# A change to a kernel

A Trainium2 kernel in raw Bass. Each change is traced through the code before it is run; then its result is given, and at the end why.

## The inputs

From the reference program:

~~~python
D_MODEL = 1024
BATCH = 1
SEQ = 256
DEPTH = 2
N_MIXERS = 2
N_META = 16
D_FF = 2816
CONV_WIDTH = 3
HEAD_DIM = 64
V_DIM = 2 * HEAD_DIM
N_HEADS = D_MODEL // (2 * HEAD_DIM)
ROT_DIM = HEAD_DIM // 4
ROPE_THETA = 500000.0
Q_BLOCK = 128
FRONT_PAD = Q_BLOCK - N_META
N_CONV_LAYERS = (DEPTH + N_MIXERS - 1) // N_MIXERS
N_ATTN_LAYERS = DEPTH // N_MIXERS
NORM_EPS = 1e-6
SUBLN_EPS = 1e-5
NEG_INF = -1e30
DEPTH_2 = 1
HEAD_DIM_2 = 128
DSA_HEADS = 4
MOBA_HEADS = 4
IDX_HEADS = 8
IDX_DIM = 64
DSA_TOPK_MAX = 256
MOBA_BLOCK = 256
MOBA_TOPK = 3
D_FF_2 = -(-8 * D_MODEL // 768) * 256
ROPE_THETA_2 = 10000.0
EPS = 1e-6
NEG = -1e30
DSA_Q_BLOCK = 128
MOBA_Q_BLOCK = 32
DSA_W = DSA_HEADS * HEAD_DIM_2
MOBA_W = MOBA_HEADS * HEAD_DIM_2
IN_SIZES = (DSA_W, DSA_W, DSA_W, IDX_HEADS * IDX_DIM, IDX_DIM, IDX_HEADS,
            MOBA_W, MOBA_W, MOBA_W, D_MODEL, D_MODEL)
IN_W = sum(IN_SIZES)
N_MOD = 6
_drawn_inputs = setup_inputs
def setup_inputs(seed=0):
    out = dict(first_inputs(seed))
    for name, value in second_inputs(seed + 1).items():
        if name != "x":
            out[name + "_2"] = value
    return out
def setup_inputs(seed=0):
    import zlib
    import numpy as np
    out = dict(_drawn_inputs(seed))
    spreads = {}
    factors = {'attn_subln_g': 4.648,
     'ln_ffn2': 3.121,
     'b_mod_2': 3.16,
     'g_mix_norm_2': 8.0,
     'g_ffn_norm_2': 6.875,
     'g_q_dsa_2': 8.0,
     'g_k_dsa_2': 8.0,
     'g_q_moba_2': 8.0,
     'g_k_moba_2': 8.0}
    for name, (base, spread) in spreads.items():
        noise = np.random.default_rng([zlib.crc32(name.encode()), seed]).standard_normal(out[name].shape)
        drawn = base * np.exp(spread * noise) if base else spread * noise
        out[name] = __import__('jax').numpy.asarray(drawn.astype(out[name].dtype))
    for name, factor in factors.items():
        out[name] = (out[name] * factor).astype(out[name].dtype)
    return out
~~~

## The kernel

This version passes the check below. Parts that the changes do not touch are left out, as marked.

~~~python
import math
from contextlib import ExitStack
import numpy as np
import concourse.bass as bass
from concourse import mybir
F32, F32R, BF16 = mybir.dt.float32, mybir.dt.float32r, mybir.dt.bfloat16
ACT = mybir.ActivationFunctionType
ALU = mybir.AluOpType
AX = mybir.AxisListType
P = 128
D = 1024
KT = D // P
SEQ, META = 256, 16
TOK = SEQ + META
# ... lines 15 to 27 left out
MOD_PARTS = 4
MOD_PER = MOD_UNITS // MOD_PARTS
V_LN = 0
V_CONV = V_LN + 96
V_BMOD = V_CONV + 24
V_GMIX = V_BMOD + 48
V_GFFN = V_GMIX + 8
# ... lines 35 to 38 left out
V_ALL = V_LAM + 4
C_ONES, C_IDENT, C_ROT1, C_ROT2, C_ROTI, C_COS1, C_SIN1, C_MASK = 0, 128, 256, 384, 512, 640, 912, 1184
C_ALL = C_MASK + TOK
class Stage:
    def __init__(self, plan, name, units, tiles, tokens, k_outer, quad_banks=False, tail=False):
        self.name, self.units, self.tiles, self.T = name, units, tiles, tokens
        self.u0, self.t0 = plan["u"], plan["t"]
# ... lines 46 to 74 left out
def build(nc, w_units, mod_units, x_in, vectors, constants, tables2, out):
    ctx = ExitStack()
    with ctx:
# ... lines 78 to 86 left out
        for layer in range(2):
            stage("gate_up", ("up", 2 * layer), 22, 44, TOK, False)
            stage("down", ("down", 2 * layer), 11, 8, TOK, True)
            if layer == 0:
                stage("conv_in", "conv_in", 12, 24, TOK, False)
                stage("proj", "conv_out", 4, 8, TOK, True)
                stage("gate_up", ("up", 1), 22, 44, TOK, False)
                stage("down", ("down", 1), 11, 8, TOK, True)
            else:
                stage("qkv", "qkv", 12, 24, TOK, False, True)
                stage("proj", "attn_out", 4, 8, SEQ, True)
                stage("gate_up", ("up", 3), 22, 44, SEQ, False)
                stage("down", ("down", 3), 11, 8, SEQ, True)
# ... lines 100 to 103 left out
        stage("gate_up", ("up", 4), 22, 44, SEQ, False)
        stage("down", ("down", 4), 11, 8, SEQ, True)
# ... lines 106 to 135 left out
        qkv2 = {n: at(n, i * 4 * KB, [P, 4, SEQ]) for i, n in enumerate(("q_a", "k_a"))}
# ... lines 137 to 173 left out
        vec = sb("vec", [P, V_ALL])
        g_out = sb("g_out", [P, 49])
        mod = sb("mod", [P, 48])
        gain2 = sb("gain2", [P, 16])
# ... lines 178 to 190 left out
        ps = ctx.enter_context(nc.psum_tensor("ps", [P, 8, 512], F32))
# ... lines 192 to 194 left out
        S = {n: sem(n) for n in (
            "hi_ready", "lo_ready", "weights_used", "tile_done", "tile_evicted",
            "x_hi_ready", "x_ready", "act_in_ready", "a_hi_ready", "a_ready", "silu_done",
            "sq_ready", "sq_used", "sumsq_ready", "stats_done", "std_ready", "rstd_columns", "rstd_spread", "rstd_kept", "f_ready",
            "h_ready", "full_ready", "head_columns", "head_spread",
            "silu_c_ready", "mod_used", "mod_psum", "mod_evicted", "setup_done", "lam_in", "lam_sums", "lam_exp",
# ... lines 201 to 204 left out
            "vec_chain")}
# ... lines 206 to 208 left out
            def up(self, name, k=1):
                self.n[name] = self.n.get(name, 0) + k
                return self.n[name]
# ... lines 212 to 218 left out
        def end_of(st):
            return st.u0 + st.units
# ... lines 221 to 231 left out
        def _(gp):
            gp.dma_start(h[:, :, :], x_in).then_inc(inputs_loaded, 16)
            gp.dma_start(vec[:, :], vectors).then_inc(inputs_loaded, 16)
# ... lines 235 to 242 left out
            gp.wait_ge(S["mod_evicted"], MOD_PARTS)
            gp.dma_start(tab[:, :, :], tables2).then_inc(tables_loaded, 16)
        @block.tensor
        def _(pe):
# ... lines 247 to 252 left out
            def wait_bank(st, t, shift=0):
# ... lines 254 to 259 left out
                pe.wait_ge(S["tile_evicted"], n + shift)
            def group(st, g, xs, i=0, x_base=None, bank_busy=None, between=None):
                for half in range(2):
                    u = st.u0 + 2 * g + half + (1 if st.name == "w_in" else 0)
                    pe.wait_ge(S["lo_ready"], u + 1 + 4 * i)
                    for kk in range(4):
                        k = 4 * half + kk
                        if x_base is not None:
                            pe.wait_ge(S["x_ready"], x_base + k + 1)
                        for m in range(GROUP):
                            t = st.t0 + GROUP * g + m + (4 if st.name == "w_in" else 0)
                            if k == 0:
                                wait_bank(st, t, 8 * i)
                                if bank_busy is not None:
# ... lines 274 to 278 left out
                        if between is not None:
                            for job in between.get(k, ()):
# ... lines 281 to 283 left out
            def k_outer(st, xs, a_base):
                for n in range(st.units):
                    u = st.u0 + n
# ... lines 287 to 304 left out
                return [0, P] if T == 2 * P else [0, P, T - P]
            def column_sums(T, bank):
                pe.wait_ge(S["sumsq_ready"], c.up("sumsq_ready"))
                for n, at_token in enumerate(starts(T)):
                    ins = pe.matmul(ps[:, bank, n:n + 1], sq_sum[:, at_token:at_token + P], ones[:, 0:1],
                                    start=True, stop=True)
                ins.then_inc(S["stats_done"], 1)
            def spread(T, bank):
                pe.wait_ge(S["rstd_columns"], c.up("rstd_columns"))
                for n, at_token in enumerate(starts(T)):
                    ins = pe.matmul(ps[:, bank, at_token:at_token + P], r_col[:, n:n + 1].broadcast_to([P, P]), ident,
                                    start=True, stop=True)
                ins.then_inc(S["rstd_spread"], 1)
            def stats(T, bank):
                column_sums(T, bank)
                spread(T, bank)
            def side_bank(st):
                return 7 if st.quad else st.bank(st.t0 + 7)
            def mod_bank(st):
                return 6 if st.quad else st.bank(st.t0 + 6)
            def mod_sums(part, bank):
                pe.wait_ge(S["mod_used"], MOD_PER * (part + 1))
                for n in range(2 * MOD_PER):
                    ins = pe.matmul(ps[:, bank, 288 + n:289 + n], mod_acc[:, n // 2, (n % 2) * P:(n % 2) * P + P],
                                    ones[:, 0:1], start=True, stop=True)
                ins.then_inc(S["mod_psum"], 1)
            def wait_side(part, m=None):
                if part is not None and m in (None, 2):
                    pe.wait_ge(S["mod_evicted"], part + 1)
                if m in (None, 3):
                    pe.wait_ge(S["rstd_kept"], c.now("rstd_kept"))
            def group_0(st, x_base, part=None):
                between = {KT - 2: [lambda: column_sums(st.T, side_bank(st))]}
                if part is not None:
                    between[3] = [lambda: mod_sums(part, mod_bank(st))]
                group(st, 0, (x_hi, x_lo), x_base=x_base, between=between)
            def first_groups(st, x_base, part=None):
                bank = side_bank(st)
                group_0(st, x_base, part)
                spread(st.T, bank)
                c.up("rstd_kept")
                group(st, 1, (x_hi, x_lo), bank_busy=lambda m: wait_side(part, m))
            def gate_up(n, x_base, part=None, deferred=True):
                st = stages["up", n]
                if deferred:
                    first_groups(st, x_base, part)
                else:
                    group(st, 0, (x_hi, x_lo), x_base=x_base)
                    group(st, 1, (x_hi, x_lo), bank_busy=lambda m: wait_side(part, m))
                with pe.Fori(0, 4) as i:
                    group(st, 2, (x_hi, x_lo), i)
                    group(st, 3, (x_hi, x_lo), i)
                group(st, 10, (x_hi, x_lo))
# ... lines 358 to 360 left out
            gate_up(0, 0)
            k_outer(stages["down", 0], (a_hi, a_lo), A0["up", 0])
            conv = stages["conv_in"]
            stats(TOK, side_bank(conv))
# ... lines 365 to 369 left out
            stats(TOK, side_bank(stages["up", 1]))
            gate_up(1, X0["up", 1])
            k_outer(stages["down", 1], (a_hi, a_lo), A0["up", 1])
            stats(TOK, side_bank(stages["up", 2]))
            gate_up(2, X0["up", 2], 1)
            k_outer(stages["down", 2], (a_hi, a_lo), A0["up", 2])
            qkv = stages["qkv"]
            stats(TOK, 7)
# ... lines 378 to 410 left out
            def turn_p(s):
# ... lines 412 to 414 left out
                for w, at_key in enumerate((0, META, META + P)[:s % 2 + 2]):
# ... lines 416 to 453 left out
            spread(TOK, 7)
            c.up("rstd_kept")
            group(qkv, 1, xs, between={
# ... lines 457 to 459 left out
            group(qkv, 2, xs, between={
# ... lines 461 to 466 left out
            group(qkv, 3, xs, between={
# ... lines 468 to 471 left out
            group(qkv, 4, xs, between={
# ... lines 473 to 478 left out
            group(qkv, 5, xs, between={
# ... lines 480 to 497 left out
                values(s)
            subln_sums(1)
            subln_spread(0)
            subln_spread(1)
            attn_out = stages["attn_out"]
            pe.wait_ge(S["act_in_ready"], I0["qkv"] + 4)
            k_outer(attn_out, (a_hi, a_lo), A0["qkv"])
            stats(SEQ, side_bank(stages["up", 3]))
            gate_up(3, X0["up", 3])
            k_outer(stages["down", 3], (a_hi, a_lo), A0["up", 3])
            w_in = stages["w_in"]
            stats(SEQ, 7)
            mod_sums(3, 6)
            stats(SEQ, 7)
            def small_group():
                u = w_in.u0
                pe.wait_ge(S["lo_ready"], u + 1)
                for k in range(KT):
                    pe.wait_ge(S["x_ready"], X0["w_in"] + k + 1)
                    for m in range(2):
                        if k == 0:
                            wait_bank(w_in, w_in.t0 + m)
                        ins = three_pass(ps[:, m, 0:SEQ], u % RING, (k * 2 + m) * P, x_hi[:, k, 0:SEQ],
                                         x_lo[:, k, 0:SEQ], k == 0, k == KT - 1)
                        if k == KT - 1:
                            ins.then_inc(S["tile_done"], 2)
            def rotate(matrix, src, tiles, bank):
                if tiles == 1:
# ... lines 526 to 595 left out
            pe.wait_ge(S["mod_evicted"], 4)
# ... lines 597 to 642 left out
            stats(SEQ, side_bank(stages["up", 4]))
            gate_up(4, X0["up", 4], deferred=False)
            k_outer(stages["down", 4], (a_hi, a_lo), A0["up", 4])
        @block.vector
        def _(dve):
            c = Count()
            nxt = [0]
            def chain(ins):
                ins.then_inc(S["vec_chain"], 1)
                dve.wait_ge(S["vec_chain"], c.up("vec_chain"))
# ... lines 653 to 656 left out
            def split_to(u_end):
                while nxt[0] < min(u_end, n_units):
                    low_part(nxt[0])
                    nxt[0] += 1
            def low_half(half):
                u, cols = nxt[0], slice(half * UNIT // 2, (half + 1) * UNIT // 2)
                if half == 0:
                    dve.wait_ge(S["hi_ready"], u + 1)
                ins = dve.tensor_tensor(w_lo[:, u % RING, cols], raw[:, u % RING, cols],
                                        w_hi[:, u % RING, cols].bitcast(F32), ALU.subtract)
                if half == 1:
                    ins.then_inc(S["lo_ready"], 1)
                    nxt[0] += 1
            def bcast(row, T, n=2):
                return row[:, 0:T].unsqueeze(1).broadcast_to([P, n, T])
            def gated_eviction(n, g, i=0):
# ... lines 673 to 679 left out
                if n < 4:
                    dve.tensor_tensor(gate, ps[:, b:b + 2, 0:T], bcast(rstd, T), ALU.mult).then_inc(S["tile_evicted"], 2)
                else:
                    dve.tensor_copy(gate, ps[:, b:b + 2, 0:T]).then_inc(S["tile_evicted"], 2)
                dve.wait_ge(S["tile_done"], t + 4 + 8 * i)
                if n < 4:
                    dve.tensor_tensor(up, ps[:, b + 2:b + 4, 0:T], bcast(rstd, T), ALU.mult).then_inc(S["tile_evicted"], 2)
                else:
                    dve.tensor_copy(up, ps[:, b + 2:b + 4, 0:T]).then_inc(S["tile_evicted"], 2)
                dve.wait_ge(S["tile_evicted"], st.evicted(t + 4) + 8 * i)
                dve.wait_ge(S["silu_done"], S0["up", n] + g + 1 + 2 * i)
                dve.tensor_tensor(up, gate, up, ALU.mult).then_inc(S["act_in_ready"], 1)
# ... lines 692 to 698 stand in the diff
                    gated_eviction(n, g)
                split_to(st.u0 + 9)
                with dve.Fori(0, 4) as i:
                    u = st.u0 + 9
                    gated_eviction(n, 2, i)
                    low_part(u, i)
                    low_part(u + 1, i)
                    gated_eviction(n, 3, i)
# ... lines 707 to 712 stand in the diff
                    dve.wait_ge(mod_loaded, 16 * (MOD_PER * part + n + 1))
                    if part == 0 and n == 0:
                        dve.wait_ge(S["silu_c_ready"], 1)
                    elif n == 0:
                        dve.wait_ge(S["mod_psum"], part)
                    acc = mod_acc[:, n, :]
                    chain(dve.tensor_scalar(acc, mod_w[:, 0, :], silu_c[:, 0:1], None, ALU.mult))
                    for j in range(1, 8):
                        ins = dve.scalar_tensor_tensor(acc, mod_w[:, j, :], silu_c[:, j:j + 1], acc, ALU.mult, ALU.add)
                        if j < 7:
                            chain(ins)
                    ins.then_inc(S["mod_used"], 1)
                    yield
            def mod_evict(part, bank):
                cols = slice(2 * MOD_PER * part, 2 * MOD_PER * (part + 1))
                dve.wait_ge(S["mod_psum"], part + 1)
# ... lines 729 to 741 stand in the diff
                dve.wait_ge(S["sq_ready"], c.now("sq_ready") + m + 1)
                first = sq[:, 0, 0:T] if m == 1 else sq_sum[:, 0:T]
                if m > 1:
                    dve.wait_ge(S["sq_used"], c.now("sq_used") + m - 1)
                dve.tensor_tensor(sq_sum[:, 0:T], first, sq[:, m % 2, 0:T], ALU.add)\
                   .then_inc(S["sq_used" if m < 7 else "sumsq_ready"], 1)
# ... lines 748 to 778 stand in the diff
                for m in range(8 + 2):
                    if update and m < 8:
                        if normed:
                            if m >= 2:
                                dve.wait_ge(S["h_ready"], n_h + m - 1)
                            dve.tensor_tensor(pair_a[:, m % 2, 0:T], f[:, m, 0:T], spread[:, 0:T], ALU.mult)\
                               .then_inc(S["vec_chain"], 1)
                            c.up("vec_chain")
                    k = m - 1
                    if update and 0 <= k < 8:
                        src = f[:, k, 0:T]
                        if normed:
                            src = pair_a[:, k % 2, 0:T]
                            dve.wait_ge(S["vec_chain"], n_v + k + 1)
                        dve.scalar_tensor_tensor(h[:, k, off:off + T], src, gain[:, k:k + 1], h[:, k, off:off + T],
                                                 ALU.mult, ALU.add).then_inc(S["h_ready"], 1)
                    k = m - 2
                    if k >= 0 and nx is not None:
                        if deferred:
                            dve.wait_ge(S["x_hi_ready"], c.up("x_hi_ready"))
                            dve.scalar_tensor_tensor(x_lo[:, k, 0:T], h[:, k, off:off + T], next_gain[:, k:k + 1],
                                                     x_hi[:, k, 0:T].bitcast(F32), ALU.mult, ALU.subtract)\
                               .then_inc(S["x_ready"], 1)
                        add_square(k, T)
                if update:
                    c.up("h_ready", 8)
                if nx is None:
                    return
# ... lines 807 to 812 stand in the diff
                        dve.tensor_tensor(f[:, m, 0:T], h[:, m, off:off + T], spread[:, 0:T], ALU.mult)\
                           .then_inc(S["vec_chain"], 1)
                        c.up("vec_chain")
                    k = m - 1
                    if 0 <= k < 8:
                        dve.wait_ge(S["vec_chain"], c.now("vec_chain") - (1 if m < 8 else 0))
                        dve.tensor_scalar(f[:, k, 0:T], f[:, k, 0:T], next_gain[:, k:k + 1], shift[:, k:k + 1],
                                          ALU.mult, ALU.add).then_inc(S["full_ready"], 1)
                    k = m - 2
                    if k >= 0:
                        dve.wait_ge(S["x_hi_ready"], c.up("x_hi_ready"))
# ... lines 824 to 836 stand in the diff
            def side_bank(st):
                return 7 if st.quad else st.bank(st.t0 + 7)
            dve.memset(eps[:, 0:1], EPS)
            dve.memset(eps[:, 1:2], SUBLN_EPS)
            dve.wait_ge(inputs_loaded, 48)
            for n in range(4):
                dve.tensor_scalar(g_out[:, 8 * n:8 * n + 8], ln(n // 2, 1 + 4 * (n % 2)), 0.5, None, ALU.mult)
            dve.tensor_scalar(g_out[:, 48:49], vec[:, V_SUB:V_SUB + 1], 1.0 - LAMBDA_INIT, None, ALU.mult)
            chain(dve.tensor_tensor(lam[:, 0:2], vec[:, V_LAM:V_LAM + 4:2], vec[:, V_LAM + 1:V_LAM + 4:2], ALU.mult))
            dve.wait_ge(mask_loaded, 16)
            dve.tensor_copy(ident_b[:, :], ident)
            dve.tensor_copy(mask[:, :], f[:, 0, :]).then_inc(S["lam_in"], 1)
            dve.wait_ge(S["lam_in"], 1)
# ... lines 850 to 860 stand in the diff
            for g in range(6):
                split_to(conv.u0 + 2 * g + 5)
                t = conv.t0 + GROUP * g
                b = t % 8
                if g < 4:
                    for q, dst in enumerate((pair_a, pair_b)):
                        dve.wait_ge(S["tile_done"], t + 2 + 2 * q)
                        dve.tensor_tensor(dst[:, :, :], ps[:, b + 2 * q:b + 2 * q + 2, 0:TOK], bcast(rstd, TOK),
                                          ALU.mult).then_inc(S["tile_evicted"], 2)
                    dve.wait_ge(S["tile_evicted"], conv.evicted(t + 4))
                    chain(dve.tensor_tensor(pair_a[:, :, :], pair_a[:, :, :], pair_b[:, :, :], ALU.mult))
                    taps = [V_CONV + 8 * j + 2 * g for j in range(3)]
                    for back in range(3):
                        for m in range(2):
                            y, w = f[:, 2 * g + m, back:TOK], vec[:, taps[2 - back] + m:taps[2 - back] + m + 1]
                            if back == 0:
                                ins = dve.tensor_scalar(y, pair_a[:, m, :], w, None, ALU.mult)
                            else:
                                ins = dve.scalar_tensor_tensor(y, pair_a[:, m, 0:TOK - back], w, y, ALU.mult, ALU.add)
                            if m == 0:
                                ins.then_inc(S["vec_chain"], 1)
                                c.up("vec_chain")
                            else:
                                chain(ins)
                else:
                    for q, dst in enumerate((pair_a, pair_b)):
# ... lines 887 to 890 left out
                            dve.wait_ge(S["a_ready"], A0["conv_in"] + 2 * q + 2)
                        dve.tensor_tensor(dst[:, :, :], ps[:, b + 2 * q:b + 2 * q + 2, 0:TOK], bcast(rstd, TOK),
                                          ALU.mult).then_inc(S["tile_evicted"], 2)
                        dve.wait_ge(S["tile_evicted"], conv.evicted(t + 2 + 2 * q))
                        dve.tensor_tensor(dst[:, :, :], dst[:, :, :], f[:, k:k + 2, :], ALU.mult)\
                           .then_inc(S["act_in_ready"], 1)
                    for q, src in enumerate((pair_a, pair_b)):
                        k = 4 * (g - 4) + 2 * q
                        dve.wait_ge(S["a_hi_ready"], E0["conv_in"] + 2 * (g - 4) + q + 1)
                        dve.tensor_tensor(a_lo[:, k:k + 2, :], src[:, :, :], a_hi[:, k:k + 2, :].bitcast(F32),
# ... lines 901 to 913 stand in the diff
            def evict4(st, g, dst, T, scaled):
                t = st.t0 + GROUP * g + (4 if st.name == "w_in" else 0)
                dve.wait_ge(S["tile_done"], t + 4)
                if scaled:
                    ins = dve.tensor_tensor(dst, ps[:, 0:4, 0:T], bcast(rstd, T, 4), ALU.mult)
                else:
                    ins = dve.tensor_copy(dst, ps[:, 0:4, 0:T])
                ins.then_inc(S["tile_evicted"], 4)
                dve.wait_ge(S["tile_evicted"], st.evicted(t + 4))
            def maxima(n, scale):
# ... lines 924 to 927 left out
                chain(dve.tensor_reduce(col[:, 0:2], ps[:, 4:6, 0:n], AX.X, ALU.max))
                dve.tensor_scalar(col[:, 2:4], col[:, 0:2], -scale, None, ALU.mult).then_inc(S["max_ready"], 1)
            def factors():
# ... lines 931 to 934 left out
                chain(dve.reciprocal(col[:, 6:8], col[:, 4:6]))
# ... lines 936 to 941 left out
            def combine(s):
                n = META + P * (s % 2 + 1)
                col = factors()
                chain(dve.tensor_scalar(col[:, 7:8], col[:, 7:8], lam[:, 5:6], None, ALU.mult))
                chain(dve.tensor_scalar(pair_a[:, 1, 0:n], pair_a[:, 1, 0:n], col[:, 7:8], None, ALU.mult))
                if s:
                    dve.wait_ge(S["p_turned"], s)
                dve.scalar_tensor_tensor(pair_b[:, 0, 0:n], pair_a[:, 0, 0:n], col[:, 6:7], pair_a[:, 1, 0:n],
                                         ALU.mult, ALU.subtract).then_inc(S["weights_ready"], 1)
                c.up("p_turned")
            def rope(g, m):
                x, turned = qk1[:, g % 2, m, :], f[:, 4 + m, :]
                dve.wait_ge(S["rotated"], c.up("rotated"))
                dve.tensor_tensor(turned, ps[:, 7, 0:TOK], sin1, ALU.mult).then_inc(S["rotation_read"], 1)
                dve.tensor_tensor(x, x, cos1, ALU.mult).then_inc(S["vec_chain"], 1)
                dve.wait_ge(S["rotation_read"], c.up("rotation_read"))
                dve.wait_ge(S["vec_chain"], c.up("vec_chain"))
                dve.tensor_tensor(x, x, turned, ALU.add).then_inc(S["qk_ready"], 1)
# ... lines 960 to 962 left out
            def subln(r):
                x = o1[:, 2 * r:2 * r + 2, :].rearrange("p a n -> p (a n)")
                dve.wait_ge(S["head_spread"], c.up("head_spread"))
                dve.scalar_tensor_tensor(x, x, g_out[:, 48:49], ps[:, 7, :], ALU.mult, ALU.mult)\
# ... lines 967 to 975 left out
            low_half(0)
            rope(0, 0)
            low_half(1)
            rope(0, 2)
            rope(0, 1)
            low_half(0)
            rope(0, 3)
            low_half(1)
            evict4(qkv, V_GROUP[0], v1_T[:, :, :], TOK, True)
            peak(0)
            low_half(0)
            combine(0)
            peak(1)
            low_half(1)
# ... lines 990 to 993 left out
            low_half(0)
            combine(3)
            low_half(1)
            evict_qk(1)
            low_half(0)
            rope(1, 0)
            low_half(1)
# ... lines 1001 to 1004 left out
            low_half(0)
            combine(4)
            peak(5)
            low_half(1)
            evict_qk(2)
            combine(5)
            low_half(0)
# ... lines 1012 to 1014 left out
            low_half(1)
# ... lines 1016 to 1019 left out
            low_half(0)
            rope(2, 3)
            low_half(1)
# ... lines 1023 to 1026 left out
            low_half(0)
            combine(8)
            peak(9)
            low_half(1)
# ... lines 1031 to 1035 left out
            low_half(0)
# ... lines 1037 to 1040 left out
            low_half(1)
# ... lines 1042 to 1046 left out
            combine(12)
            rope(3, 3)
            for s in range(13, 16):
                peak(s)
                if s < 15:
                    low_half(s - 13)
                combine(s)
            head_roots()
            for r in (2, 3):
                subln(r)
            for r in (2, 3):
# ... lines 1058 to 1065 stand in the diff
                cos, sin = tab[:, 2 * which, :], tab[:, 2 * which + 1, :]
                dve.wait_ge(S["rotated"], c.up("rotated"))
                if c.now("roped"):
                    dve.wait_ge(S["roped"], c.now("roped"))
                c.up("roped")
                if tiles == 1:
                    dve.tensor_tensor(work1[:, 0, :], ps[:, bank, 0:SEQ], sin, ALU.mult)
                    chain(dve.tensor_tensor(x, x, cos, ALU.mult))
                    ins = dve.tensor_tensor(x, x, work1[:, 0, :], ALU.add)
                else:
                    for m in range(2):
                        dve.tensor_tensor(work1[:, 2 * m:2 * m + 2, :], ps[:, bank + m, :].rearrange("p (a n) -> p a n", a=2),
                                          bcast(sin, SEQ, 2), ALU.mult)
                    chain(dve.tensor_tensor(x, x, bcast(cos, SEQ, 4), ALU.mult))
                    ins = dve.tensor_tensor(x, x, work1[:, :, :], ALU.add)
                ins.then_inc(S["roped"], 1)
            def qk2_job(n, name):
# ... lines 1083 to 1086 left out
                dve.scalar_tensor_tensor(flat, flat, vec[:, V_GQK + n:V_GQK + n + 1], ps[:, 5:7, :], ALU.mult, ALU.mult)\
                   .then_inc(S["normed_heads"], 1)
                rope2(x, 0, 4, 6)
            def idx_scores(qt, batch):
# ... lines 1091 to 1094 left out
                for b in range(4):
                    i = 4 * batch + b
                    before = mask[:, META + P - P * qt:META + P - P * qt + n] if i == 0 else score[:, qt, 0:n]
                    ins = dve.scalar_tensor_tensor(score[:, qt, 0:n], src[:, b, 0:n], wi[:, qt, i:i + 1], before,
                                                   ALU.mult, ALU.add)
                    if b < 3:
                        chain(ins)
                ins.then_inc(S["idx_used"], 1)
                dve.wait_ge(S["idx_used"], e)
            def select(qt):
                n = P * (qt + 1)
                x = score[:, qt, 0:n]
                for _ in range(TOPK // 8):
                    chain(dve.max(top8[:, :], x))
                    chain(dve.match_replace(x, top8[:, :], x, TAKEN))
                chain(dve.tensor_scalar(x, x, TAKEN / 2, NEG, ALU.is_gt, ALU.mult))
                dve.tensor_tensor(sel[:, qt, 0:n], x, mask[:, META + P - P * qt:META + P - P * qt + n],
                                  ALU.add).then_inc(S["sel_ready"], 1)
            def attend2(which, pair, qt):
# ... lines 1114 to 1116 left out
                for comp in range(2):
                    ins = dve.tensor_scalar(pair_b[:, comp, 0:n], pair_a[:, comp, 0:n], col[:, 6 + comp:7 + comp],
                                            None, ALU.mult)
# ... lines 1120 to 1126 left out
            u0 = w_in.u0
            split_to(u0 + 5)
# ... lines 1129 to 1134 left out
            for g in range(11):
                split_to(u0 + 2 * g + 6)
# ... lines 1137 to 1143 left out
                split_to(u0 + 2 * g + 7)
                if g == 0:
                    rope2(ki[:, :], 1, 1, 4)
                    dve.wait_ge(S["w_turned"], 1)
                    for qt in range(2):
                        ins = dve.tensor_scalar(wi[:, qt, :], ps[:, 5, qt * P:qt * P + 8], IDX_SCALE, None, ALU.mult)
# ... lines 1150 to 1179 left out
            split_to(end_of(dsa) + 3)
            dve.wait_ge(S["gate_ready"], 4)
            for m in range(0, 8, 2):
                t = dsa.t0 + m
                dve.wait_ge(S["tile_done"], t + 2)
                dve.tensor_tensor(gates[:, m:m + 2, :], ps[:, t % 8:t % 8 + 2, 0:SEQ], gates[:, m:m + 2, :],
                                  ALU.mult).then_inc(S["tile_evicted"], 2)
            split_to(end_of(moba) + 3)
            for m in range(0, 8, 2):
# ... lines 1189 to 1193 left out
                dve.tensor_tensor(x, ps[:, t % 8:t % 8 + 2, 0:SEQ], gates[:, 8 + m:10 + m, :],
                                  ALU.mult).then_inc(S["tile_evicted"], 2)
                dve.wait_ge(S["tile_evicted"], moba.evicted(t + 2))
                dve.tensor_tensor(x, x, gates[:, m:m + 2, :], ALU.add).then_inc(S["act_in_ready"], 1)
# ... lines 1198 to 1200 left out
            tail(w_out, mod[:, 16:24], stages["up", 4], gain2[:, 8:16], shift=mod[:, 24:32], normed=False)
            before_evictions(stages["up", 4], deferred=False)
            gate_up(4)
            down(4)
            last = stages["down", 4]
            for m in range(8):
                dve.wait_ge(S["tile_done"], last.t0 + m + 1)
                dve.scalar_tensor_tensor(h[:, m, META:TOK], ps[:, last.bank(last.t0 + m), 0:SEQ], mod[:, 40 + m:41 + m],
                                         h[:, m, META:TOK], ALU.mult, ALU.add).then_inc(S["h_ready"], 1)
        @block.scalar
        def _(act):
            c = Count()
            nxt = [0]
            def high_part(u, i=0):
# ... lines 1215 to 1218 left out
                act.activation(w_hi[:, u % RING, :], raw[:, u % RING, :], ACT.Copy).then_inc(S["hi_ready"], 1)
            def split_to(u_end):
                while nxt[0] < min(u_end, n_units):
                    high_part(nxt[0])
                    nxt[0] += 1
            def gated(n, g, i=0):
# ... lines 1225 to 1229 left out
                act.activation(a_hi[:, bass.ds(2 * g + 4 * i, 2), 0:T], pair_b[:, :, 0:T], ACT.Copy)\
                   .then_inc(S["a_hi_ready"], 1)
            def gate_up(n):
                st = stages["up", n]
                for g in range(2):
                    split_to(st.u0 + 2 * g + 5)
                    gated(n, g)
                split_to(st.u0 + 9)
                with act.Fori(0, 4) as i:
                    u = st.u0 + 9
                    gated(n, 2, i)
                    high_part(u, i)
                    high_part(u + 1, i)
                    gated(n, 3, i)
                    high_part(u + 2, i)
                    high_part(u + 3, i)
                nxt[0] = st.u0 + 25
                gated(n, 10)
# ... lines 1248 to 1250 left out
                act.activation(sq[:, m % 2, 0:T], src, ACT.Square).then_inc(S["sq_ready"], 1)
            def root(T, bank):
                act.wait_ge(S["stats_done"], c.up("stats_done"))
                n = 2 if T == 2 * P else 3
                act.activation(std_col[:, 0:n], ps[:, bank, 0:n], ACT.Sqrt, bias=eps[:, 0:1], scale=1.0 / D)\
                   .then_inc(S["std_ready"], 1)
            def tail(st, nx, next_gain, full=False, normed=True, bank=None):
                T = st.T
                off = TOK - T
                split_to(nx.u0 + 3)
                act.activation(eps[:, 2:3], eps[:, 0:1], ACT.Sqrt)
# ... lines 1262 to 1270 stand in the diff
                prepare(T, off, next_gain, full, bank)
            def prepare(T, off, next_gain, full, bank, update=True):
                for m in range(8):
                    if update:
                        act.wait_ge(S["h_ready"], c.up("h_ready"))
                    if not full:
                        act.activation(x_hi[:, m, 0:T], h[:, m, off:off + T], ACT.Identity,
                                       scale=next_gain[:, m:m + 1]).then_inc(S["x_hi_ready"], 1)
                    square(m, h[:, m, off:off + T], T)
                c.up("sq_used", 6)
                if full:
                    root(T, bank)
                    for m in range(8):
                        act.wait_ge(S["full_ready"], c.up("full_ready"))
                        act.activation(x_hi[:, m, 0:T], f[:, m, 0:T], ACT.Copy).then_inc(S["x_hi_ready"], 1)
            def before_evictions(nx, bank):
                split_to(nx.u0 + 5)
                root(nx.T, bank)
            def ln(layer, which):
                at_col = V_LN + 8 * (6 * layer + which)
                return vec[:, at_col:at_col + 8]
            def side_bank(st):
                return 7 if st.quad else st.bank(st.t0 + 7)
            act.wait_ge(inputs_loaded, 48)
            act.activation(silu_c[:, :], vec[:, V_C:V_C + 8], ACT.Silu).then_inc(S["silu_c_ready"], 1)
            act.wait_ge(S["lam_sums"], 1)
            act.activation(lam[:, 2:4], ps[:, 7, 0:2], ACT.Exp).then_inc(S["lam_exp"], 1)
            split_to(3)
            prepare(TOK, 0, ln(0, 0), False, None, update=False)
            before_evictions(stages["up", 0], side_bank(stages["up", 0]))
            gate_up(0)
            conv = stages["conv_in"]
            tail(stages["down", 0], conv, ln(0, 2), bank=side_bank(conv))
            before_evictions(conv, side_bank(conv))
            for g in range(6):
                split_to(conv.u0 + 2 * g + 5)
                if g >= 4:
                    for q, src in enumerate((pair_a, pair_b)):
                        k = 4 * (g - 4) + 2 * q
                        act.wait_ge(S["act_in_ready"], I0["conv_in"] + 2 * (g - 4) + q + 1)
                        act.activation(a_hi[:, k:k + 2, :], src[:, :, :], ACT.Copy).then_inc(S["a_hi_ready"], 1)
            up1, up2, qkv, up3, w_in = (stages["up", 1], stages["up", 2], stages["qkv"], stages["up", 3], stages["w_in"])
            tail(stages["conv_out"], up1, ln(0, 4), bank=side_bank(up1))
            before_evictions(up1, side_bank(up1))
            gate_up(1)
            tail(stages["down", 1], up2, ln(1, 0), bank=side_bank(up2))
            before_evictions(up2, side_bank(up2))
            gate_up(2)
            tail(stages["down", 2], qkv, ln(1, 2), bank=7)
# ... lines 1320 to 1332 left out
            def store_p(s):
                w = s % 2 + 2
                act.wait_ge(S["p_turned"], c.up("p_turned"))
                act.activation(pT1[:, 0:w, :], ps[:, 6, 0:w * P].rearrange("p (w n) -> p w n", w=w), ACT.Copy)\
                   .then_inc(S["pT_ready"], 1)
            def store_o(s):
                head, cols = s // 2, slice(P * (s % 2), P * (s % 2) + P)
                act.wait_ge(S["pv_done"], s + 1)
                act.activation(o1[:, head, cols], ps[:, 6, 3 * P:4 * P], ACT.Copy).then_inc(S["o_evicted"], 1)
# ... lines 1342 to 1344 left out
            def store_v(n):
                g, w = n // 3, n % 3
                act.wait_ge(S["turned"], n + 1)
                act.activation(v1[:, w, 4 * g:4 * g + 4, :], ps[:, 7, :].rearrange("p (a n) -> p a n", a=4),
                               ACT.Copy).then_inc(S["v_stored"], 1)
# ... lines 1350 to 1355 left out
            def subln_hi(r):
                heads = slice(2 * r, 2 * r + 2)
                act.wait_ge(S["act_in_ready"], I0["qkv"] + r + 1)
                act.activation(a_hi[:, heads, 0:SEQ], o1[:, heads, :], ACT.Copy).then_inc(S["a_hi_ready"], 1)
            def split():
                split_to(nxt[0] + 1)
# ... lines 1362 to 1426 left out
            tail(stages["attn_out"], up3, ln(1, 4), bank=side_bank(up3))
            before_evictions(up3, side_bank(up3))
            gate_up(3)
            tail(stages["down", 3], w_in, None, full=True, bank=7)
# ... lines 1431 to 1438 left out
            def store_v2(n, dst):
                act.wait_ge(S["turned"], 6 + n + 1)
                act.activation(dst[:, :, :, :], ps[:, 4:6, :].rearrange("p k (a n) -> p k a n", a=4), ACT.Copy)\
                   .then_inc(S["v_stored"], 1)
            def attend2(qt):
# ... lines 1444 to 1446 left out
                act.activation(pT2[:, 0:2 * (qt + 1), :], ps[:, 6, 0:2 * n].rearrange("p (w n) -> p w n", n=P),
                               ACT.Copy).then_inc(S["pT_ready"], 1)
            u0 = w_in.u0
            c.n["roped"] = 2
            split_to(u0 + 5)
            for g in range(11):
                split_to(u0 + 2 * g + 7)
# ... lines 1454 to 1484 left out
            for which in range(2):
                heads = slice(4 * which, 4 * which + 4)
                act.wait_ge(S["o_evicted"], 16 + 2 * which + 2)
                act.activation(o2_hi[:, heads, :], f[:, heads, 0:SEQ], ACT.Copy).then_inc(S["a_hi_ready"], 1)
# ... lines 1489 to 1493 left out
            split_to(end_of(dsa) + 3)
            split_to(end_of(moba) + 3)
            for m in range(0, 8, 2):
                x = (pair_a, pair_b)[m // 2 % 2][:, :, 0:SEQ]
                act.wait_ge(S["act_in_ready"], I0["br"] + m // 2 + 1)
                act.activation(z_hi[:, m:m + 2, :], x, ACT.Copy).then_inc(S["a_hi_ready"], 1)
            up4 = stages["up", 4]
            tail(stages["w_out"], up4, None, full=True, normed=False, bank=side_bank(up4))
            split_to(up4.u0 + 5)
            gate_up(4)
            split_to(n_units)
# ... lines 1505 to 1508 left out
def _constants():
# ... lines 1510 to 1523 left out
    def table(tokens, dim, theta, block):
# ... lines 1525 to 1528 left out
        for b in range(0, P, block):
            for part in range(2):
                cos[b + part * half:b + (part + 1) * half] = np.cos(ang)
                sin[b + part * half:b + (part + 1) * half] = np.sin(ang)
# ... lines 1533 to 1537 left out
def _layout(a):
# ... lines 1539 to 1545 left out
    def gate_up(w):
        return grouped(pairs(w, [s for g in range(FT // 2) for s in (256 * g, FF + 256 * g)]))
    units = []
    for i in range(2):
        units += [gate_up(a["ffn1_w_gu"][i]), k_outer(a["ffn1_w_down"][i])]
# ... lines 1551 to 1560 left out
        units += [gate_up(a["ffn2_w_gu"][i]), k_outer(a["ffn2_w_down"][i])]
# ... lines 1562 to 1566 left out
    units += [k_outer(a["w_br_dsa_2"][0]), k_outer(a["w_br_moba_2"][0]), k_outer(a["w_out_2"][0]),
              gate_up(a["w_gate_up_2"][0]), k_outer(a["w_down_2"][0])]
# ... lines 1569 to 1596 left out
~~~

## The check

Each version is built for the chip and then run in the instruction-level simulator with its race detector on. The run must end, and the outputs must be finite and agree with the reference within bounds. A version can fail by a data race, a semaphore race, a deadlock, NaN or inf, wrong values, a read of memory that it has not written, or a refusal by the build. The simulator fills memory that was never written with NaN and refuses most reads of bytes that still belong to an earlier tile. The race detector takes semaphore waits and drains, with what follows from them, as order. Queue order serves between TensorE's matmuls and transposes, except in the row-tile case below; on another engine it does not order a compute instruction's write after an earlier compute instruction's read, whatever the distance. It also counts as data races, when nothing orders them, two engines on one PSUM bank and 32-partition quadrant, reads included; two matmuls from different row tiles of one tiling mode into one bank and quadrant; and two Pool instructions in which different Q7 cores both read or both write the same 16 partitions, the cores being counted from each operand's start partition. A wait on an engine's compute instruction covers its earlier compute instructions. Most reads of SBUF or PSUM bytes last written under another tensor's name are refused, padding included.

## Change 1, to the kernel above

~~~diff
--- before.py
+++ after.py
@@ -692,7 +692,7 @@
                 dve.wait_ge(S["a_hi_ready"], e + 1 + 2 * i)
                 k = bass.ds(2 * g + 4 * i, 2)
                 dve.tensor_tensor(a_lo[:, k, 0:T], up, a_hi[:, k, 0:T].bitcast(F32), ALU.subtract).then_inc(S["a_ready"], 2)
-            def gate_up(n):
+            def gate_up(n, mod_work=iter(())):
                 st = stages["up", n]
                 for g in range(2):
                     split_to(st.u0 + 2 * g + 5)
@@ -707,6 +707,7 @@
                     low_part(u + 2, i)
                     low_part(u + 3, i)
                 nxt[0] = st.u0 + 25
+                next(mod_work, None)
                 gated_eviction(n, 10)
             def mod_part(part):
                 for n in range(MOD_PER):
@@ -729,13 +730,12 @@
                 dve.tensor_tensor(mod[:, cols], ps[:, bank, 288:288 + 2 * MOD_PER],
                                   vec[:, V_BMOD + 2 * MOD_PER * part:V_BMOD + 2 * MOD_PER * (part + 1)],
                                   ALU.add).then_inc(S["mod_evicted"], 1)
-            def down(n, part=None):
+            def down(n, mod_work=iter(())):
                 st = stages["down", n]
-                work = mod_part(part) if part is not None else iter(())
-                for n, u in enumerate(range(nxt[0], end_of(st) + 3)):
+                for n, u in enumerate(range(nxt[0], end_of(st) + 1)):
                     split_to(u + 1)
-                    if n in (0, 2, 3, 5, 6, 8):
-                        next(work, None)
+                    if n in (0, 2, 3, 5, 6):
+                        next(mod_work, None)
             def add_square(m, T):
                 if m == 0:
                     return
@@ -748,31 +748,37 @@
             def squares_done():
                 c.up("sq_ready", 8)
                 c.up("sq_used", 6)
-            def root(T):
+            def root(T, between=None):
                 n = 2 if T == 2 * P else 3
                 dve.wait_ge(S["std_ready"], c.up("std_ready"))
                 dve.reciprocal(r_col[:, 0:n], std_col[:, 0:n]).then_inc(S["rstd_columns"], 1)
+                if between is not None:
+                    between()
                 dve.wait_ge(S["rstd_spread"], c.up("rstd_spread"))
             def tail(st, gain, nx, next_gain, shift=None, normed=True, part=None):
                 T = st.T
                 off = TOK - T
-                split_to(nx.u0 + 3)
+                split_to(nx.u0 + 1)
                 if normed:
                     for m in range(8):
                         add_square(m, T)
                     squares_done()
-                    root(T)
-                if part is not None:
-                    mod_evict(part, 6)
-                    dve.wait_ge(S["mod_evicted"], MOD_PARTS)
-                    for w in range(2):
-                        chain(dve.tensor_scalar(gain2[:, 8 * w:8 * w + 8], mod[:, 8 + 24 * w:16 + 24 * w], 1.0, None, ALU.add))
-                        chain(dve.tensor_tensor(gain2[:, 8 * w:8 * w + 8], gain2[:, 8 * w:8 * w + 8],
-                                                vec[:, V_GMIX + 8 * w:V_GMIX + 8 * w + 8], ALU.mult))
-                if not normed:
+                    low_half(0)
+                    root(T, between=lambda: low_half(1))
+                else:
                     dve.wait_ge(S["f_ready"], 8 * 7)
-                update_and_prepare(T, off, gain, next_gain, shift, normed, nx, spread=ps[:, side_bank(nx), :])
-            def update_and_prepare(T, off, gain, next_gain, shift, normed, nx, update=True, spread=None):
+                update_and_prepare(T, off, gain, next_gain, shift, normed, nx, spread=ps[:, side_bank(nx), :], part=part)
+            def second_gains(part):
+                mod_evict(part, 6)
+                dve.wait_ge(S["mod_evicted"], MOD_PARTS)
+                for w in range(2):
+                    dve.tensor_scalar(gain2[:, 8 * w:8 * w + 8], mod[:, 8 + 24 * w:16 + 24 * w], 1.0, None, ALU.add)\
+                       .then_inc(S["vec_chain"], 1)
+                dve.wait_ge(S["vec_chain"], c.up("vec_chain", 2))
+                for w in range(2):
+                    chain(dve.tensor_tensor(gain2[:, 8 * w:8 * w + 8], gain2[:, 8 * w:8 * w + 8],
+                                            vec[:, V_GMIX + 8 * w:V_GMIX + 8 * w + 8], ALU.mult))
+            def update_and_prepare(T, off, gain, next_gain, shift, normed, nx, update=True, spread=None, part=None):
                 n_h = c.now("h_ready")
                 n_v = c.now("vec_chain")
                 deferred = shift is None
@@ -807,6 +813,8 @@
                 squares_done()
                 if deferred:
                     return
+                if part is not None:
+                    second_gains(part)
                 root(T)
                 for m in range(8 + 2):
                     if m < 8:
@@ -824,13 +832,14 @@
                         dve.tensor_tensor(x_lo[:, k, 0:T], f[:, k, 0:T], x_hi[:, k, 0:T].bitcast(F32),
                                           ALU.subtract).then_inc(S["x_ready"], 1)
             def before_evictions(nx, deferred=True, part=None):
-                split_to(nx.u0 + 5)
+                split_to(nx.u0 + 4)
                 if deferred:
-                    root(nx.T)
+                    root(nx.T, between=lambda: split_to(nx.u0 + 5))
                     dve.tensor_copy(rstd[:, 0:nx.T], ps[:, side_bank(nx), 0:nx.T]).then_inc(S["rstd_kept"], 1)
                     if part is not None:
                         mod_evict(part, 6 if nx.quad else nx.bank(nx.t0 + 6))
                     dve.wait_ge(S["rstd_kept"], c.up("rstd_kept"))
+                split_to(nx.u0 + 5)
             def ln(layer, which):
                 at_col = V_LN + 8 * (6 * layer + which)
                 return vec[:, at_col:at_col + 8]
@@ -850,11 +859,12 @@
             dve.wait_ge(S["lam_exp"], 1)
             chain(dve.tensor_tensor(lam[:, 4:5], lam[:, 2:3], lam[:, 3:4], ALU.subtract))
             chain(dve.tensor_scalar(lam[:, 5:6], lam[:, 4:5], LAMBDA_INIT, None, ALU.add))
-            split_to(3)
+            split_to(2)
             update_and_prepare(TOK, 0, None, ln(0, 0), None, False, stages["up", 0], update=False)
             before_evictions(stages["up", 0])
-            gate_up(0)
-            down(0, 0)
+            mod_work = mod_part(0)
+            gate_up(0, mod_work)
+            down(0, mod_work)
             conv = stages["conv_in"]
             tail(stages["down", 0], g_out[:, 0:8], conv, ln(0, 2))
             before_evictions(conv, part=0)
@@ -901,13 +911,15 @@
                                           ALU.subtract).then_inc(S["a_ready"], 2)
             tail(stages["conv_out"], ln(0, 3), stages["up", 1], ln(0, 4))
             before_evictions(stages["up", 1])
-            gate_up(1)
-            down(1, 1)
+            mod_work = mod_part(1)
+            gate_up(1, mod_work)
+            down(1, mod_work)
             up2 = stages["up", 2]
             tail(stages["down", 1], g_out[:, 8:16], up2, ln(1, 0))
             before_evictions(up2, part=1)
-            gate_up(2)
-            down(2, 2)
+            mod_work = mod_part(2)
+            gate_up(2, mod_work)
+            down(2, mod_work)
             qkv = stages["qkv"]
             tail(stages["down", 2], g_out[:, 16:24], qkv, ln(1, 2))
             before_evictions(qkv, part=2)
@@ -1058,8 +1070,9 @@
                 subln_lo(r)
             tail(stages["attn_out"], ln(1, 3), stages["up", 3], ln(1, 4))
             before_evictions(stages["up", 3])
-            gate_up(3)
-            down(3, 3)
+            mod_work = mod_part(3)
+            gate_up(3, mod_work)
+            down(3, mod_work)
             w_in = stages["w_in"]
             tail(stages["down", 3], g_out[:, 24:32], w_in, gain2[:, 0:8], shift=mod[:, 0:8], part=3)
             def rope2(x, which, tiles, bank):
@@ -1262,9 +1275,9 @@
                 for m in range(8):
                     sums = ps[:, st.bank(st.t0 + m), 0:T]
                     act.wait_ge(S["tile_done"], st.t0 + m + 1)
-                    act.activation(f[:, m, 0:T], sums, ACT.Copy).then_inc(S["f_ready"], 1)
                     if normed:
                         square(m, sums, T)
+                    act.activation(f[:, m, 0:T], sums, ACT.Copy).then_inc(S["f_ready"], 1)
                 if normed:
                     c.up("sq_used", 6)
                     root(T, bank)
~~~

### Trace

1. The hunks in diff order.
- `gate_up` (DVE) takes `mod_work` and calls `next(mod_work, None)` before group 10's eviction. It touches `mod_acc`, `mod_w`, `mod_loaded`, `mod_psum`, `mod_used`.
- `down` takes the same generator, splits units only to `end_of(st) + 1`, and advances the work at n in (0, 2, 3, 5, 6).
- `root` (DVE) gains a `between` callback after the reciprocal.
- `tail` (DVE) splits to `nx.u0 + 1`, then uses `low_half(0)` and `low_half(1)` around `root`. Its `else` keeps the `f_ready` wait. `part` moves on to `update_and_prepare`.
- `second_gains` holds the old `gain2` work, and is called after `squares_done()`.
- `before_evictions` splits to `nx.u0 + 4`, with `u0 + 5` inside `root`.
- Setup has `split_to(2)`; the calls pass generators.
- ScalarE `tail`: the copy of `sums` into `f[:, m]`, which increments `f_ready`, moves behind `square(m, sums, T)`.

2. Count of the modulation work. `mod` has 48 columns, and each part covers `2 * MOD_PER` of them over 4 parts, so `MOD_PER` is 6. After `gate_up`, `nxt[0]` is `st.u0 + 25`. For up 0 that is 25; down 0 occupies units 22 to 32, so `end_of` is 33. The loop covers 25 to 33, n = 0 to 8. Five advances plus one in `gate_up` give 6. The count closes.

3. Can the earlier first advance block? Part 1 waits `mod_psum` >= 1. `group_0` emits `mod_sums` in an earlier group 0, before gate_up(1)'s group 10. For part 2, `gate_up(2, X0["up", 2], 1)` emits part 1's sums in its own group 0, ahead of group 10. Part 0 waits only for `silu_c_ready` and the load. The load's waits are left out; nothing printed makes it depend on group 10. No cycle appears. Default `iter(())` for `gate_up(4)` yields nothing, as wanted.

4. Low parts. `tail` leaves `nxt[0] = nx.u0 + 1`; `low_half(0)` waits `hi_ready` for that unit, and ScalarE has done `split_to(nx.u0 + 3)` ahead of its squares. `low_half(1)` runs after `reciprocal(...).then_inc(S["rstd_columns"], 1)`, so the spread does not depend on it. Then `nxt[0]` is `nx.u0 + 2`. `before_evictions` continues to `u0 + 4` and `u0 + 5`, which ScalarE reaches before its own root. PE's group 0 needs `u0` and `u0 + 1` for `k` up to 7, and `column_sums` comes at k = 6. Both units are split before `root` waits. No deadlock there.
The ring-reuse waits of `low_part` and `high_part` are left out, so that side is not judged.

5. `second_gains`. It waits `mod_psum` >= 4. PE at w_in runs `stats(SEQ, 7)`, `mod_sums(3, 6)`, `stats(SEQ, 7)`. The first spread needs DVE's first root, done in `tail`; `mod_sums` needs `mod_used` 24, done in `down(3)`. So the wait can be met. The two `tensor_scalar` writes are waited by `c.up("vec_chain", 2)`, and each product is chained. Outside `second_gains`, `gain2` and `mod[:, 0:8]` are first read in the later `full` loop, since `next_gain` in the first loop is used only when `deferred`. `n_v` is taken before, and used only in the first loop. This closes.

6. The ScalarE swap, consumer side on DVE. Does DVE still read a finished `f[:, 7]`? In the normed branch it waits `std_ready`, incremented by the ScalarE root, which follows all eight copies. A wait on an engine's compute instruction covers its earlier compute instructions. The read of `f` is ordered. In the non-normed branch, the seventh tail brings `f_ready` to 56 = 8*7. That closes.

7. The ScalarE swap, PSUM side. Which PE write follows these reads? After `k_outer(stages["down", 0], ...)` PE runs `stats(TOK, side_bank(conv))`. Its first half is `pe.wait_ge(S["sumsq_ready"], c.up("sumsq_ready"))`, then matmuls into `ps[:, bank, n:n + 1]` with n = 0, 1, 2.
Tile numbers: up 0 is 0 to 43, down 0 is 44 to 51, conv_in starts at 52. `side_bank(conv)` is `st.bank(st.t0 + 7)`, tile 59, and 59 % 8 = 3. The last tile of down 0 is 51, and 51 % 8 = 3. The body of `bank` is left out, but conv_in's own evictions use `b = t % 8`, and the dsa and moba evictions do too. A stage of eight tiles followed by side tile `nx.t0 + 7` always gives the last tile's bank under that map.

8. What orders PE's write to bank 3 after ScalarE's reads of it? The chain is: ScalarE square(7) increments `sq_ready`; DVE's `add_square(7)` waits `c.now("sq_ready") + m + 1`, that is the eighth, and increments `sumsq_ready`; PE waits it.
Before the change ScalarE's order for m = 7 was copy, then square, so the eighth `sq_ready` covered both reads of bank 3.
After it the order is square(7), then `act.activation(f[:, 7, 0:T], sums, ACT.Copy)`. The eighth `sq_ready` covers copies 0 to 6 and both the square and nothing later. Copy 7 carries only `f_ready`, and `column_sums` does not wait `f_ready`.

9. Is another order available? ScalarE's `root` waits `stats_done`, which orders the Sqrt after PE, not copy 7 before PE. `spread` waits `rstd_columns`, which follows `std_ready` and so copy 7, but `column_sums` comes earlier. DVE's `low_half(0)` lies after the `sumsq_ready` increment. `tile_done` orders the tile before the copy only. So copy 7 reads columns 0 to 271 of bank 3 on all partitions while PE may write columns 0 to 2 of that bank. The Trainium skill's PSUM page states that a TensorE write with a ScalarE read in one bank and quadrant raises a collision, so this is also a bank conflict.

10. Other transitions. down 2 to qkv uses bank 7; down 2 is tiles 180 to 187, bank 7 is tile 183, m = 3, whose copy precedes square(4), so it is covered. conv_out (76 to 83) to up 1 uses tile 91, bank 3, and 83 % 8 = 3: the same gap. down 1 (128 to 135) to up 2 uses tile 143, bank 7, equal to 135 % 8 = 7: again open.

11. Weighing. The generator counts, low halves and `second_gains` close. The reordered copy leaves its read of the last tile's bank unordered with `column_sums`, first at down 0 to conv_in. No wait can be blocked by it, so the run is not expected to hang; the race detector should report the missing order whatever the timing. The one assumption is that `bank` is `t % 8` for these stages. The forecast is a data race on PSUM.

Verdict before the run: it fails with a data race (chance of passing: 7 in 100).

### Result

The version failed with a data race.

~~~text
PsumBankConflict: PSUM bank conflict (core 0): PE WRITE(ps) and the earlier Activation READ(ps) both use PSUM bank 3, partitions 0-31, and nothing orders them: the earlier instruction is Activation instruction #94 and engine PE is only synchronized with Activation instructions through #93.
Prior Instruction I-12784 : ACT Activation out=[dt.float32@f_set+1904:[[2176, 128], [1, 272]]] in=[dt.float32@ps_set+1536:[[4096, 128], [1, 272]], 0, 1, 0] func=ActivationFunctionType.Copy  update:S[f_ready]++1
Current Instruction I-1322 :  PE Matmult wait:S[sumsq_ready]>=2 out=[dt.float32@ps_set+1536:[[4096, 128], [1, 1]]] in=[dt.float32@con_set:[[1184, 128], [1, 1]], dt.float32@sq_sum_75_set:[[272, 128], [1, 128]]] start_tensor_calc=True stop_tensor_calc=True tile_size=(128, 128) tile_position=(0, 0) 
~~~

## Trying a fix

Step 8 found it. The message's prior Copy, Activation instruction #94, is copy 7 on bank 3; PE's wait `S[sumsq_ready]>=2` reaches only #93, the eighth square. A copy placed before that square for tile 7 mends every tail.

~~~diff
--- before.py
+++ after.py
@@ -1276,7 +1276,9 @@
                     sums = ps[:, st.bank(st.t0 + m), 0:T]
                     act.wait_ge(S["tile_done"], st.t0 + m + 1)
-                    if normed:
+                    if normed and m < 7:
                         square(m, sums, T)
                     act.activation(f[:, m, 0:T], sums, ACT.Copy).then_inc(S["f_ready"], 1)
+                    if normed and m == 7:
+                        square(m, sums, T)
                 if normed:
                     c.up("sq_used", 6)
~~~

The eighth `sq_ready` now follows all eight copies, so `sumsq_ready` orders `column_sums` after every ScalarE read of the side bank, in each normed tail. Tiles 0 to 6 keep the square first. No semaphore count changes, and non-normed tails only copy. The remaining risk is a later fault in the generators, the fewer early splits or `second_gains`, hidden because the run stopped at conv_in; their printed counts close, so passing is likely. Chance of passing: 87 in 100.

The patched version passed the check.

The pass bears out that tile 7's copy was the unordered read: placed before the square, it is ordered before PE's side-bank write. A PE wait that covers the copy would order it too. The patched version was not run on a chip. The patch cures the race and gives up the square-first order for tile 7. In the down 2 to qkv tail that swap is not needed, since bank 7 is tile 3's. Putting the copy first only where `m == 7` and `st.bank(st.t0 + m) == bank` would be narrower. No run tested the generator, split or `second_gains` hunks alone.

## Why change 1 failed

The deciding rule is in the check's text and the Trainium skill's PSUM page: a TensorE write against a ScalarE read on one bank and quadrant collides, and colliding reads can return wrong data. Before the change, the square was the last read of the bank, so its semaphore released both. The columns also overlap, so `f[:, 7]` could take column sums. On the chip the result can be wrong when the accesses overlap; this was not run there.

The trace in hindsight. Step 8 decided it, by following `sq_ready` through `sumsq_ready` to PE; steps 7 and 9 gave the bank and excluded other orders. Step 7 rested on the left-out body of `bank`; the message confirms bank 3 for this pair. Step 10 holds but is incomplete: under the same `t % 8` map, whose body is left out, attn_out is 212 to 219 against side tile 227, bank 3, and down 3 is 264 to 271 with tile 271 in bank 7, both equally open in the failing version, though its run stopped earlier. Steps 3 and 4 left the load waits and ring-reuse waits open; the patched version keeps those hunks and passed, which settles them for the simulator only.

To carry over. When two reads of one PSUM bank are swapped on an engine, check which of them carries the semaphore that frees the bank; a wait on a compute instruction covers that instruction and its engine's earlier compute instructions, not later ones, so the read moved last must be ordered before the next TensorE write to that bank and quadrant, for example by a wait on it or on a later compute instruction of its engine, or by staying ahead of the signalling read.
